# FFN gate/up weight split: one ring slot in four takes its low part from a ScalarE negation and an accumulating GpSimd DMA

A Trainium2 kernel in raw Bass, reviewed for correctness before it was run.

## The reference

~~~python
import jax, jax.numpy as jnp
from jax import lax
import numpy as np
D_MODEL = 2048
BATCH = 1
SEQ = 256
DEPTH = 2
N_MIXERS = 2
N_GLA_LAYERS = (DEPTH + 1) // 2
N_FOX_LAYERS = DEPTH // 2
GLA_HEADS = 4
GLA_KEY_DIM = D_MODEL // 2
GLA_VAL_DIM = D_MODEL
GLA_HEAD_K = GLA_KEY_DIM // GLA_HEADS
GLA_HEAD_V = GLA_VAL_DIM // GLA_HEADS
GLA_GATE_RANK = 16
GLA_GATE_TEMP = 16.0
GLA_CHUNK = 64
GLA_IN = 2 * GLA_KEY_DIM + 2 * GLA_VAL_DIM + GLA_GATE_RANK
FOX_HEAD_DIM = 128
FOX_HEADS = D_MODEL // FOX_HEAD_DIM
FOX_BLOCK = 128
FOX_IN = 4 * D_MODEL + FOX_HEADS
D_FF = ((8 * D_MODEL + 2) // 3 + 255) // 256 * 256
RMS_EPS = 1e-6
kernel_name = "hybrid_gla_fox_interleaved"
def rms_norm(x, g):
    xf = x.astype(jnp.float32)
    y = xf * lax.rsqrt(jnp.mean(xf * xf, axis=-1, keepdims=True) + RMS_EPS)
    return (y * g.astype(jnp.float32)).astype(x.dtype)
def gla_mixer(h, w_in, w_g2, b_g2, o_gain, w_o):
    B, S, _ = h.shape
    H, HK, HV, C = GLA_HEADS, GLA_HEAD_K, GLA_HEAD_V, GLA_CHUNK
    proj = h @ w_in
    q, k, v, r, g_lr = jnp.split(
        proj, [GLA_KEY_DIM, 2 * GLA_KEY_DIM, 2 * GLA_KEY_DIM + GLA_VAL_DIM,
               2 * GLA_KEY_DIM + 2 * GLA_VAL_DIM], axis=-1)
    log_a = jax.nn.log_sigmoid((g_lr @ w_g2 + b_g2).astype(jnp.float32)) / GLA_GATE_TEMP
    def heads(t, dh):
        return t.reshape(B, S, H, dh).transpose(0, 2, 1, 3).astype(jnp.float32)
    q = heads(q, HK) * (HK ** -0.5)
    k = heads(k, HK)
    v = heads(v, HV)
    la = heads(log_a, HK)
    nc = S // C
    def chunks(t):
        return t.reshape(B, H, nc, C, t.shape[-1]).transpose(2, 0, 1, 3, 4)
    qc, kc, vc = chunks(q), chunks(k), chunks(v)
    bc = jnp.cumsum(chunks(la), axis=-2)
    causal = jnp.tril(jnp.ones((C, C), dtype=bool))
    def step(state, inp):
        q_i, k_i, v_i, b_i = inp
        diff = b_i[:, :, :, None, :] - b_i[:, :, None, :, :]
        decay = jnp.exp(jnp.where(causal[:, :, None], diff, -jnp.inf))
        attn = jnp.einsum('bhtk,bhsk,bhtsk->bhts', q_i, k_i, decay)
        o = attn @ v_i + jnp.einsum('bhtk,bhkv->bhtv', q_i * jnp.exp(b_i), state)
        b_last = b_i[:, :, -1:, :]
        state = (jnp.exp(b_last[:, :, 0, :])[..., None] * state
                 + jnp.einsum('bhsk,bhsv->bhkv', k_i * jnp.exp(b_last - b_i), v_i))
        return state, o
    state0 = jnp.zeros((B, H, HK, HV), jnp.float32)
    _, o = lax.scan(step, state0, (qc, kc, vc, bc))
    o = o.transpose(1, 0, 3, 2, 4).reshape(B, S, H, HV)
    o = rms_norm(o, o_gain).reshape(B, S, GLA_VAL_DIM).astype(h.dtype)
    return (o * jax.nn.silu(r)) @ w_o
def fox_mixer(h, w_in, b_f, q_gain, k_gain, w_o):
    B, S, _ = h.shape
    H, HD, BLK = FOX_HEADS, FOX_HEAD_DIM, FOX_BLOCK
    proj = h @ w_in
    q, k, v, f_lr, og = jnp.split(
        proj, [D_MODEL, 2 * D_MODEL, 3 * D_MODEL, 3 * D_MODEL + H], axis=-1)
    q = rms_norm(q.reshape(B, S, H, HD), q_gain).transpose(0, 2, 1, 3)
    k = rms_norm(k.reshape(B, S, H, HD), k_gain).transpose(0, 2, 1, 3)
    v = v.reshape(B, S, H, HD).transpose(0, 2, 1, 3)
    log_f = jax.nn.log_sigmoid((f_lr + b_f).astype(jnp.float32))
    c = jnp.cumsum(log_f.transpose(0, 2, 1), axis=-1)
    scale = HD ** -0.5
    nb = S // BLK
    q_blocks = q.reshape(B, H, nb, BLK, HD).transpose(2, 0, 1, 3, 4)
    cq_blocks = c.reshape(B, H, nb, BLK).transpose(2, 0, 1, 3)
    key_pos = jnp.arange(S)
    def block(args):
        qb, cqb, i = args
        q_pos = i * BLK + jnp.arange(BLK)
        logits = jnp.einsum('bhqd,bhkd->bhqk', qb, k).astype(jnp.float32) * scale
        logits = logits + (cqb[..., None] - c[:, :, None, :])
        logits = jnp.where(key_pos[None, :] <= q_pos[:, None], logits, -jnp.inf)
        p = jax.nn.softmax(logits, axis=-1)
        return jnp.einsum('bhqk,bhkd->bhqd', p.astype(v.dtype), v)
    o = lax.map(block, (q_blocks, cq_blocks, jnp.arange(nb)))
    o = o.transpose(1, 0, 3, 2, 4).reshape(B, S, D_MODEL)
    return (o * jax.nn.sigmoid(og)) @ w_o
def swiglu(h, w_gate, w_up, w_down):
    return (jax.nn.silu(h @ w_gate) * (h @ w_up)) @ w_down
def setup_inputs(seed: int = 0) -> dict:
    key = jax.random.key(seed)
    ks = jax.random.split(key, 17)
    f32 = jnp.float32
    def nrm(k, shape, scale):
        return jax.random.normal(k, shape, f32) * scale
    D = D_MODEL
    return {
        "x": nrm(ks[0], (BATCH, SEQ, D), 1.0),
        "norm_mix": 1.0 + nrm(ks[1], (DEPTH, D), 0.02),
        "norm_ffn": 1.0 + nrm(ks[2], (DEPTH, D), 0.02),
        "gla_w_in": nrm(ks[3], (N_GLA_LAYERS, D, GLA_IN), D ** -0.5),
        "gla_w_g2": nrm(ks[4], (N_GLA_LAYERS, GLA_GATE_RANK, GLA_KEY_DIM), GLA_GATE_RANK ** -0.5),
        "gla_b_g2": nrm(ks[5], (N_GLA_LAYERS, GLA_KEY_DIM), 0.02),
        "gla_o_gain": 1.0 + nrm(ks[6], (N_GLA_LAYERS, GLA_HEAD_V), 0.02),
        "gla_w_o": nrm(ks[7], (N_GLA_LAYERS, GLA_VAL_DIM, D), GLA_VAL_DIM ** -0.5),
        "fox_w_in": nrm(ks[8], (N_FOX_LAYERS, D, FOX_IN), D ** -0.5),
        "fox_b_f": 1.0 + nrm(ks[9], (N_FOX_LAYERS, FOX_HEADS), 0.1),
        "fox_q_gain": 1.0 + nrm(ks[10], (N_FOX_LAYERS, FOX_HEAD_DIM), 0.02),
        "fox_k_gain": 1.0 + nrm(ks[11], (N_FOX_LAYERS, FOX_HEAD_DIM), 0.02),
        "fox_w_o": nrm(ks[12], (N_FOX_LAYERS, D, D), D ** -0.5),
        "ffn_w_gate": nrm(ks[13], (DEPTH, D, D_FF), D ** -0.5),
        "ffn_w_up": nrm(ks[14], (DEPTH, D, D_FF), D ** -0.5),
        "ffn_w_down": nrm(ks[15], (DEPTH, D_FF, D), D_FF ** -0.5),
    }
def reference(x, norm_mix, norm_ffn, gla_w_in, gla_w_g2, gla_b_g2, gla_o_gain, gla_w_o,
              fox_w_in, fox_b_f, fox_q_gain, fox_k_gain, fox_w_o,
              ffn_w_gate, ffn_w_up, ffn_w_down):
    for i in range(DEPTH):
        h = rms_norm(x, norm_mix[i])
        j = i // N_MIXERS
        if i % N_MIXERS == 0:
            mix = gla_mixer(h, gla_w_in[j], gla_w_g2[j], gla_b_g2[j], gla_o_gain[j], gla_w_o[j])
        else:
            mix = fox_mixer(h, fox_w_in[j], fox_b_f[j], fox_q_gain[j], fox_k_gain[j], fox_w_o[j])
        x = x + mix
        h = rms_norm(x, norm_ffn[i])
        x = x + swiglu(h, ffn_w_gate[i], ffn_w_up[i], ffn_w_down[i])
    return x
_drawn_inputs = setup_inputs
def setup_inputs(seed=0):
    import zlib
    import numpy as np
    out = dict(_drawn_inputs(seed))
    spreads = {}
    factors = {'norm_ffn': 3.019,
     'gla_b_g2': 8.0,
     'gla_o_gain': 4.389,
     'fox_b_f': 36.2,
     'fox_q_gain': 32.992,
     'fox_k_gain': 34.592}
    for name, (base, spread) in spreads.items():
        noise = np.random.default_rng([zlib.crc32(name.encode()), seed]).standard_normal(out[name].shape)
        drawn = base * np.exp(spread * noise) if base else spread * noise
        out[name] = __import__('jax').numpy.asarray(drawn.astype(out[name].dtype))
    for name, factor in factors.items():
        out[name] = (out[name] * factor).astype(out[name].dtype)
    return out
~~~

## The kernel before

This version passed the check below.

Parts that the change does not touch are left out, as marked.

~~~python
from contextlib import ExitStack
import numpy as np
import concourse.bass as bass
from concourse import mybir
F32 = mybir.dt.float32
F32R = mybir.dt.float32r
U32 = mybir.dt.uint32
ALU = mybir.AluOpType
ACT = mybir.ActivationFunctionType
AX = mybir.AxisListType
P = 128
Q = 32
SLOTS = 4
KC_CHUNK = 2
N = 512
TB = 2
LEVELS = (64, 32, 16, 8, 4, 2, 1)
NEG = -3.0e38
EPS = 1e-6
class Lin:
    def __init__(self, base, per=0, reg=None):
        self.base, self.per, self.reg = base, per, reg
# ... lines 23 to 30 left out
    def v(self):
        return self.base if self.reg is None else self.reg * self.per + self.base
def wait(eng, sem, count):
    if count.reg is not None or count.base > 0:
        eng.wait_ge(sem, count.v)
def build(nc, x, norm_mix, norm_ffn, gla_w_in, gla_w_g2, gla_b_g2, gla_o_gain, gla_w_o,
          fox_w_in, fox_b_f, fox_q_gain, fox_k_gain, fox_w_o, w_gate, w_up, w_down, out):
    S, D = x.shape[1], x.shape[2]
    KC = D // P
    DT = D // N
    CH = KC // KC_CHUNK
    DFF = w_gate.shape[2]
    FT = DFF // N
    HC = DFF // P
    HCH = HC // KC_CHUNK
    R = gla_w_g2.shape[1]
    KD = gla_w_g2.shape[2]
    GF = KD // P
    HV = gla_o_gain.shape[1]
    GH = D // HV
    FPH = GF // GH
    HD = fox_q_gain.shape[1]
    FH = D // HD
    QT = KD // N
    assert S == TB * P and HV == N and HD == P and R == FH == 16
    C = {}
# ... lines 57 to 63 left out
    G = {}
# ... lines 65 to 69 left out
    C_GV = C["gla_in"] + 2 * QT * CH
    C_FV = C["fox_in"] + 2 * DT * CH
    ctx = ExitStack()
    with ctx:
        def sb(name, shape, dt=F32):
            return ctx.enter_context(nc.sbuf_tensor(name, shape, dt))
        def sem(name):
            return ctx.enter_context(nc.semaphore(name))
        ALIGN = 2048
        sb("pad", [P, (-(-(-nc.sbuf_base // 32) * 32)) % ALIGN // 4])
        xres = sb("xres", [P, TB, D])
        xt_hi = sb("xt_hi", [P, KC, S], F32R)
        xt_lo = sb("xt_lo", [P, KC, S], F32R)
        raw = sb("raw", [P, SLOTS, KC_CHUNK * N])
        w_hi = sb("w_hi", [P, SLOTS, KC_CHUNK * N], F32R)
        w_lo = sb("w_lo", [P, SLOTS, KC_CHUNK * N], F32R)
        stage = sb("stage", [P, TB, N])
        act = sb("act", [P, TB, N])
        ident = sb("ident", [P, P])
        flip = sb("flip", [P, P])
        masks = sb("masks", [P, len(LEVELS) + 1, P])
        grow = sb("grow", [84, P])
        gcol = sb("gcol", [P, 84])
        b_f = sb("b_f", [FH, 1])
        ones = sb("ones", [P, R])
# ... lines 95 to 109 left out
        room = [0]
        def at(name, shape, offset, dt=F32):
            size = 4 * int(np.prod(shape[1:]))
            room[0] = max(room[0], offset + size)
            return nc.alloc_sbuf_tensor_at(name, shape, dt, offset=base + offset)
        K = 1024
# ... lines 116 to 130 left out
        NW = Q + R
        NCOLS = KC * NW + P - NW
# ... lines 133 to 156 left out
        c_dram = nc.dram_tensor("minus_c", [FH, S], F32, kind="Internal").ap()
        acc = ctx.enter_context(nc.psum_tensor("acc", [P, 2, TB, N], F32))
        tp = ctx.enter_context(nc.psum_tensor("tp", [P, 4, S], F32))
        wk = ctx.enter_context(nc.psum_tensor("wk", [P, 2, N], F32))
# ... lines 161 to 190 left out
        o_mm, o_out, o_sq, o_rstd = sem("o_product"), sem("o_out"), sem("o_squared"), sem("o_rstd")
        head_sum, head_rstd = sem("head_sums"), sem("head_rstd")
        fqk_staged, fqk_turned, k_scaled = sem("fox_qk_staged"), sem("fox_qk_turned"), sem("fox_k_scaled")
        c_ready, c_stored, bias_landed, bias_ready = (sem("minus_c_ready"), sem("minus_c_stored"),
                                                      sem("bias_landed"), sem("bias_ready"))
        qk_mm, prob_done, max_done, prob_turned, pT_done = (sem("logits"), sem("prob_done"), sem("max_done"),
                                                            sem("prob_turned"), sem("prob_T_done"))
        neg_made = sem("causal_mask_made")
        fv_done, og_done, pv_mm, rec_done = sem("fox_v_done"), sem("og_done"), sem("pv_product"), sem("rec_done")
        block = ctx.enter_context(nc.Block())
        GAIN_MIX0, GAIN_MIX1, GAIN_FFN0, GAIN_FFN1, GAIN_O, BIAS_G, GAIN_QK = 0, 16, 32, 48, 64, 68, 76
        ROW_LOADS = 5
        @block.sync
        def _(sp):
            def load(src, row, col, c, j):
                slot = j % SLOTS
                wait(sp, lo_done, c + (j - SLOTS + 1))
                sp.dma_start(
                    raw[:, slot, :].rearrange("p (k n) -> p k n", n=N),
                    src[row:row + KC_CHUNK * P, bass.ds(col, N) if not isinstance(col, int) else slice(col, col + N)]
                    .rearrange("(k p) n -> p k n", p=P)).then_inc(landed[slot], 16)
            def project(src, col0, tiles, c0):
                with sp.Fori(0, tiles // 2) as i:
                    for j in range(2 * CH):
                        load(src, j % CH * KC_CHUNK * P, i * (2 * N) + (col0 + j // CH * N),
                             Lin(c0, 2 * CH, i), j)
            def swiglu(layer, c_up, c_down):
                with sp.Fori(0, FT) as i:
                    for j in range(2 * CH):
                        load((w_gate, w_up)[j // CH][layer], j % CH * KC_CHUNK * P, i * N,
                             Lin(c_up, 2 * CH, i), j)
                with sp.Fori(0, DT // 2) as i:
                    for j in range(2 * HCH):
                        load(w_down[layer], j % HCH * KC_CHUNK * P, i * (2 * N) + j // HCH * N,
                             Lin(c_down, 2 * HCH, i), j)
            def load_x(h):
                s = slice(h * KC_CHUNK * P, (h + 1) * KC_CHUNK * P)
                sp.dma_start(xres[:, :, s], x[0, :, s].rearrange("(b p) n -> p b n", p=P)) \
                    .then_inc(x_landed[h], 16)
            x_before = {0: (0,), 1: (1,), 2: (2,), 3: (3,), 4: (4, 5), 5: (6,), 6: (7,)}
# ... lines 231 to 241 left out
            for b in range(TB):
                sp.wait_ge(staged, G["ffn1"] + FT + DT + b)
                sp.dma_start(out[0, b * P:(b + 1) * P, (DT - 1) * N:DT * N], stage[:, b, :]).then_inc(last_stored, 16)
            sp.wait_ge(last_stored, 16 * TB)
        @block.tensor
        def _(pe):
            def turn(n, second=ident):
                wait(pe, tp_hi, n)
                wait(pe, tp_lo, n)
                wait(pe, staged, n + 1)
                for kk in range(N // P):
                    for b in range(TB):
                        last = pe.transpose(tp[:, kk, b * P:(b + 1) * P], stage[:, b, kk * P:(kk + 1) * P],
                                            (second if b else ident)[:, :])
                last.then_inc(turned, 1)
            def tile(pair, c, off, hi, lo, chunks=CH, turn_n=None, mid=None, before=None, ready=None,
                     rows_first=False, second=ident):
                for j in range(chunks):
                    if before is not None:
                        before(j)
                    if ready is not None and j == chunks - 2:
                        pe.wait_ge(tp_hi, ready)
                        pe.wait_ge(tp_lo, ready)
                    if j == 4:
                        if turn_n is not None:
                            turn(turn_n, second)
                        if mid is not None:
                            mid()
                    if j == 6 and turn_n is not None:
                        wait(pe, tp_hi, turn_n + 1)
                        wait(pe, tp_lo, turn_n + 1)
                    slot = (c.base + off + j) % SLOTS
                    wait(pe, lo_done, c + (off + j + 1))
                    order = [(r, b) for r in range(KC_CHUNK) for b in range(TB)]
                    if rows_first and j == chunks - 1:
# ... lines 277 to 303 left out
                last.then_inc(row_done, 1)
            def out_and_ffn(c_o, g_o, c_up, g_up, c_down, g_down, second):
                for t in range(DT):
                    tile(t % 2, Lin(c_o), t * CH, yt_hi, yt_lo, turn_n=Lin(g_o - 1) if t == 0 else None,
                         second=second)
                tile(0, Lin(c_up), 0, xt_hi, xt_lo, turn_n=Lin(g_up - 1))
                tile(1, Lin(c_up), CH, xt_hi, xt_lo)
                with pe.Fori(1, FT) as i:
                    cc = Lin(c_up, 2 * CH, i)
                    tile(0, cc, 0, xt_hi, xt_lo)
                    tile(1, cc, CH, xt_hi, xt_lo)
                pe.wait_ge(tp_hi, g_up + FT - 1)
                pe.wait_ge(tp_lo, g_up + FT - 1)
                for t in range(DT):
                    tile(t % 2, Lin(c_down), t * HCH, ht_hi, ht_lo, HCH,
                         ready=g_up + FT if t == 0 else None, rows_first=g_down is None and t == DT - 1)
            def half_turn(h):
                if h >= 2:
                    pe.wait_ge(half_hi, h - 1)
                    pe.wait_ge(half_lo, h - 1)
# ... lines 324 to 344 left out
            def first_turns(j):
                if j == 3:
                    pe.wait_ge(gains_ready, 1)
                    pe.wait_ge(rows_landed, 16 * ROW_LOADS)
                    pe.transpose(wk[:, 0, 0:84], grow[:, :], ident[0:84, 0:84]).then_inc(rows_turned, 1)
                if 1 <= j < CH - 1:
                    half_turn(j + 1)
                pe.wait_ge(half_hi, j + 1)
                pe.wait_ge(half_lo, j + 1)
            def flip_rstd():
                pe.wait_ge(rstd_ready, 1)
                pe.matmul(wk[:, 1, 0:TB], flip[:, :], rstd[:, 0, :], start=True, stop=True).then_inc(rstd_flipped, 1)
            levels = ["diag", "far"] + list(LEVELS)
            def z_product(half):
# ... lines 359 to 425 left out
            def logits(h0):
                for h in (h0, h0 + 1):
# ... lines 428 to 436 left out
                    pe.matmul(wk[:, h % 2, P:3 * P], fqk[:, h, P:S], fqk[:, FH + h, :], start=True,
                              stop=True).then_inc(qk_mm, 1)
            def prob_turn(h0):
                for h in (h0, h0 + 1):
# ... lines 441 to 479 left out
        def _(ac):
            chain = [0]
            def link(ins):
                ins.then_inc(act_chain, 1)
                chain[0] += 1
                ac.wait_ge(act_chain, chain[0])
            def hi(c, j):
                slot = (c.base + j) % SLOTS
                cj = c + j
                wait(ac, landed[slot], cj.rounds() * 16 + 16)
                wait(ac, chunk_used, cj + (1 - SLOTS))
                nc.scalar.activation(w_hi[:, slot, :], raw[:, slot, :], ACT.Copy).then_inc(hi_done, 1)
            def tile(c, off, empty, turned_tile=None, mid=None, chunks=CH, after_8=None, swapped_tile=None):
                for j in range(3):
                    hi(c, off + j)
                if empty is not None:
                    empty()
                for j in range(3, 7):
                    hi(c, off + j)
                if turned_tile is not None:
                    turned_tile()
                if mid is not None:
                    mid()
                hi(c, off + 7)
                if swapped_tile is not None:
                    swapped_tile()
                if chunks > CH:
                    if after_8 is not None:
                        after_8()
                    long_tail(c, off)
            def long_tail(c, off):
                with ac.Fori(0, 3) as i:
                    for j in range(SLOTS):
                        hi(Lin(c.base + off + 8, SLOTS, i), j)
# ... lines 514 to 525 left out
            def turn_x(n, gain, t, src=tp):
# ... lines 527 to 531 left out
                last.then_inc(tp_hi, 1)
            def turn_h(n, t):
                wait(ac, turned, n + 1)
                nc.scalar.activation(ht_hi[:, bass.ds(t.v * 4, 4), :] if t.reg is not None
                                     else ht_hi[:, 4 * t.base:4 * t.base + 4, :],
                                     hraw[:, :, :], ACT.Copy).then_inc(tp_hi, 1)
            def turn_y(n, t, gain):
                ac.wait_ge(turned, n + 1)
                if gain is None:
                    nc.scalar.activation(yt_hi[:, 4 * t:4 * t + 4, :], tp[:, :, :], ACT.Copy).then_inc(tp_hi, 1)
                    return
                for kk in range(4):
                    last = nc.scalar.activation(yt_hi[:, 4 * t + kk, :], tp[:, kk, :], ACT.Copy,
                                                scale=gcol[:, gain + kk:gain + kk + 1])
                last.then_inc(tp_hi, 1)
            def scaled(dst, pair, used, scale, func, done, free=None):
                wait(ac, chunk_used, used)
                if free is not None:
                    wait(ac, turned, free)
                for b in range(TB):
                    last = nc.scalar.activation(dst(b), acc[:, pair, b, :], func,
                                                scale=scale[:, b:b + 1])
                last.then_inc(done, 1)
            def narrow_split(src, hl, which):
                ac.wait_ge(narrow_landed[which], 16)
                nc.scalar.activation(hl[:, :], src[:, :], ACT.Copy).then_inc(narrow_hi, 1)
            def narrow_read(which):
                ac.wait_ge(narrow_mm, which + 1)
                nc.scalar.activation(narrow[:, :], wk[0:R, 0, 0:S], ACT.Copy)
                nc.scalar.activation(narrow_low[:, :], wk[Q:Q + R, 0, 0:S], ACT.Copy).then_inc(narrow_out, 1)
            def out_and_ffn(c_o, g_o, c_up, g_up, c_down, g_down, norm, first, first_turn, after):
                gain = (0, GAIN_FFN0, 0, GAIN_FFN1)[norm]
                for t in range(DT):
                    tile(Lin(c_o), t * CH, first if t == 0 else lambda: squares(g_o + t - 1, norm, t - 1),
                         first_turn if t == 0 else None,
                         swapped_tile=(lambda: turn_x(g_o + t - 1, gain, t - 1, hraw)) if t else None)
                def silu(i):
                    used = Lin(c_up + CH, 2 * CH, i) if i is not None else Lin(c_up + CH)
                    wait(ac, chunk_used, used)
                    wait(ac, staged, Lin(g_up, 1, i) if i is not None else Lin(g_up))
                    if i is None:
                        ac.wait_ge(rstd_ready, norm + 1)
                    for b in range(TB):
                        last = nc.scalar.activation(act[:, b, :], acc[:, 0, b, :], ACT.Silu,
                                                    scale=rstd[:, norm, b:b + 1])
                    last.then_inc(gate_done, 1)
                tile(Lin(c_up), 0, lambda: squares(g_o + 3, norm, 3), lambda: turn_x(g_o + 3, gain, 3))
                tile(Lin(c_up), CH, lambda: silu(None))
                with ac.Fori(1, FT) as i:
                    cc = Lin(c_up, 2 * CH, i)
                    tile(cc, 0, None)
                    tile(cc, CH, lambda: silu(i), lambda: turn_h(Lin(g_up - 1, 1, i), Lin(-1, 1, i)))
                for t in range(DT):
                    if g_down is None and t:
                        tile(Lin(c_down), t * HCH, None, chunks=HCH)
                    elif t == 0:
                        tile(Lin(c_down), 0, None, chunks=HCH,
                             after_8=lambda: turn_h(Lin(g_up + FT - 1), Lin(FT - 1)))
                    else:
                        tile(Lin(c_down), t * HCH, lambda: squares(g_down + t - 1, after, t - 1), chunks=HCH,
                             swapped_tile=lambda: turn_x(g_down + t - 1, (GAIN_MIX0, 0, GAIN_MIX1, 0)[after], t - 1,
# ... lines 593 to 633 left out
            def gla_rstd():
                ac.wait_ge(rstd_ready, 1)
                ac.wait_ge(rstd_flipped, 1)
                nc.scalar.activation(grstd[:, 0:1], rstd[:, 0, 0:1], ACT.Copy)
                nc.scalar.activation(grstd[:, 1:2], wk[:, 1, 1:2], ACT.Copy).then_inc(grstd_ready, 1)
                ac.wait_ge(grstd_ready, 1)
                nc.scalar.activation(qrstd[:, :], grstd[:, :], ACT.Copy, scale=(KD // GH) ** -0.5) \
# ... lines 641 to 650 left out
            def gate_weights():
                ac.wait_ge(small_landed, 64)
                nc.scalar.activation(w_g2s[:, :], w_g2[:, :], ACT.Copy).then_inc(g2_hi, 1)
            def z_read(half):
                ac.wait_ge(z_mm, half + 1)
# ... lines 656 to 660 left out
            def gate_exp():
                ac.wait_ge(z_abs, 2)
                nc.scalar.activation(absz[:, :, :], absz[:, :, :], ACT.Exp, scale=-1.0).then_inc(e_done, 1)
            def gate_ln():
                ac.wait_ge(u_done, 1)
# ... lines 666 to 733 left out
            def stage_heads(t):
                wait(ac, head_rstd, t + 1)
                wait(ac, fqk_turned, t)
                for b in range(TB):
                    for hh in range(4):
# ... lines 739 to 742 left out
            def scale_k(t):
# ... lines 744 to 747 left out
                s = fqk[:, 4 * t:4 * t + 4, :]
                nc.scalar.activation(s, s, ACT.Copy, scale=gqk[:, 0:1]).then_inc(k_scaled, 1)
            tile(Lin(cf), 0, lambda: squares(G["down0"] + 3, 2, 3),
                 lambda: turn_x(G["down0"] + 3, GAIN_MIX1, 3))
# ... lines 752 to 779 left out
            def prob_read(h0):
                for h in (h0, h0 + 1):
                    ac.wait_ge(prob_turned, h + 1)
                    src = tp[:, 2 * (h % 2):2 * (h % 2) + 2, :].rearrange("p a t -> p (a t)")
                    nc.scalar.activation(pT[:, h, :], src[:, 0:3 * P], ACT.Copy).then_inc(pT_done, 1)
            fy = G["fox_y"]
            jobs = {(0, 1): lambda: scale_k(2 * DT - 2), (1, 1): lambda: scale_k(2 * DT - 1)}
# ... lines 787 to 806 left out
            out_and_ffn(C["fox_o"], G["fox_o"], C["ffn1"], G["ffn1"], C["down1"], None, 3,
                        lambda: empty1(2 * DT - 1), lambda: turn_y(fy + 3, 3, None), None)
        @block.vector
        def _(ve):
            chain = [0]
            def link(ins):
                ins.then_inc(dve_chain, 1)
                chain[0] += 1
                ve.wait_ge(dve_chain, chain[0])
            def lo(c, j):
                slot = (c.base + j) % SLOTS
                wait(ve, hi_done, c + (j + 1))
                nc.vector.tensor_tensor(w_lo[:, slot, :], raw[:, slot, :], w_hi[:, slot, :].bitcast(F32),
                                        ALU.subtract).then_inc(lo_done, 1)
            def tile(c, off, empty=None, turned_tile=None, mid=None, chunks=CH, late=None, swaps=None, after_8=None,
                     swapped_tile=None):
                for j in range(8):
                    lo(c, off + j)
                    if j == 2 and empty is not None:
                        empty()
                    if j == 3 and late is not None:
                        late()
                    if j == 6 and turned_tile is not None:
                        turned_tile()
                    if j == 6 and mid is not None:
                        mid()
                    if swaps is not None:
# ... lines 834 to 844 left out
            def add_x(n, m, pair, used, t, saved):
# ... lines 846 to 851 left out
                nc.vector.tensor_tensor(stage[:, :, :], acc[:, pair, :, :], xres[:, :, t * N:(t + 1) * N],
                                        ALU.add).then_inc(staged, 1)
            def turn_x(n, gain, t, src=tp):
                ve.wait_ge(tp_hi, n + 1)
# ... lines 856 to 861 left out
            QUADS = [(i, j) for i in range(4) for j in range(4)]
            def swap_h(n, first, count):
                if first == 0:
                    wait(ve, staged, n + 1)
                    wait(ve, tp_hi, n)
                    wait(ve, tp_lo, n)
                src = stage[:, :, :].rearrange("p b (k c) -> p b k c", c=P)
                dst = hraw[:, :, :].rearrange("p k (b t) -> p b k t", t=P)
# ... lines 870 to 872 left out
                if first + count == len(QUADS):
                    last.then_inc(turned, 1)
            def turn_h(n, t):
                wait(ve, turned, n + 1)
                wait(ve, tp_hi, n + 1)
                s = bass.ds(t.v * 4, 4) if t.reg is not None else slice(4 * t.base, 4 * t.base + 4)
                nc.vector.tensor_tensor(ht_lo[:, s, :], hraw[:, :, :], ht_hi[:, s, :].bitcast(F32),
                                        ALU.subtract).then_inc(tp_lo, 1)
            def turn_y(n, t, gain):
                ve.wait_ge(tp_hi, n + 1)
                if gain is None:
                    nc.vector.tensor_tensor(yt_lo[:, 4 * t:4 * t + 4, :], tp[:, :, :],
                                            yt_hi[:, 4 * t:4 * t + 4, :].bitcast(F32),
                                            ALU.subtract).then_inc(tp_lo, 1)
                    return
                for kk in range(4):
# ... lines 889 to 893 left out
            def narrow_split(src, hl, which):
                ve.wait_ge(narrow_hi, which + 1)
                w, v = (t[:, 0:KC * NW].rearrange("p (k r) -> p k r", r=NW) for t in (src, hl))
                nc.vector.tensor_tensor(v[:, :, Q:Q + R], w[:, :, 0:R], v[:, :, 0:R].bitcast(F32),
                                        ALU.subtract).then_inc(narrow_lo, 1)
            def sum_narrow(which):
                ve.wait_ge(narrow_out, which + 1)
                nc.vector.tensor_tensor(narrow[:, :], narrow[:, :], narrow_low[:, :],
                                        ALU.add).then_inc(narrow_sum, 1)
                ve.wait_ge(narrow_sum, which + 1)
            def out_and_ffn(c_o, g_o, c_up, g_up, c_down, g_down, m, norm, first, first_turn, saved):
# ... lines 905 to 910 left out
                for t in range(1, DT):
                    tile(Lin(c_o), t * CH, lambda: add_o(t - 1), swaps=four_swaps(Lin(g_o + t - 1)),
                         swapped_tile=lambda: turn_x(g_o + t - 1, gain, t - 1, hraw))
                def hidden(i):
                    wait(ve, chunk_used, Lin(c_up + (i.base + 1) * 2 * CH, i.per * 2 * CH, i.reg))
                    wait(ve, gate_done, i + ((norm // 2) * FT + 1))
                    wait(ve, turned, i + g_up)
                    if i.reg is None and i.base == 0:
                        ve.wait_ge(squared, m + DT)
# ... lines 920 to 923 left out
                            out=stage[:, b, :], in0=acc[:, 1, b, :], scalar=rstd[:, norm, b:b + 1],
                            in1=act[:, b, :], op0=ALU.mult, op1=ALU.mult)
                    last.then_inc(staged, 1)
                tile(Lin(c_up), 0, lambda: add_o(3), lambda: turn_x(g_o + 3, gain, 3))
                tile(Lin(c_up), CH)
                def gate_swaps(n):
                    return lambda j: swap_h(n, 2 * (j - 3), 2) if j >= 3 else None
                def up_swaps(n):
                    return lambda j: swap_h(n, 10 + 2 * j, 2) if j < 3 else None
                tile(Lin(c_up), 2 * CH, lambda: hidden(Lin(0)), swaps=gate_swaps(Lin(g_up)))
                tile(Lin(c_up), 3 * CH, None, lambda: turn_h(Lin(g_up), Lin(0)), swaps=up_swaps(Lin(g_up)))
                with ve.Fori(2, FT) as i:
                    cc = Lin(c_up, 2 * CH, i)
                    n = Lin(g_up - 1, 1, i)
                    tile(cc, 0, lambda: hidden(Lin(-1, 1, i)), swaps=gate_swaps(n))
                    tile(cc, CH, None, lambda: turn_h(n, Lin(-1, 1, i)), swaps=up_swaps(n))
                for t in range(DT):
                    if t == 0:
                        n = Lin(g_up + FT - 1)
                        tile(Lin(c_down), 0, lambda: hidden(Lin(FT - 1)), chunks=HCH, swaps=four_swaps(n),
                             after_8=lambda: turn_h(n, Lin(FT - 1)))
                    elif g_down is None:
                        tile(Lin(c_down), t * HCH, lambda: last_x(t - 1), chunks=HCH)
                    else:
                        tile(Lin(c_down), t * HCH,
# ... lines 949 to 987 left out
            def narrow_T_read():
# ... lines 989 to 996 left out
                nc.vector.tensor_tensor(nrS[2 * Q:2 * Q + R, :], nrT[:, :], nrS[0:R, :].bitcast(F32),
                                        ALU.subtract).then_inc(nr_split, 1)
                ve.wait_ge(g2_hi, 1)
                s = slice(Q, Q + R)
                nc.vector.tensor_tensor(w_g2s[s, :], w_g2[s, :], w_g2s[s, :].bitcast(F32), ALU.subtract).then_inc(g2_lo, 1)
            def z_read(half):
                ve.wait_ge(z_mm, half + 1)
# ... lines 1004 to 1009 left out
            def gate_u():
                ve.wait_ge(e_done, 1)
                nc.vector.tensor_scalar(uu[:, :, :], absz[:, :, :], 1.0, None, ALU.add).then_inc(u_done, 1)
                ve.wait_ge(u_done, 1)
                nc.vector.scalar_tensor_tensor(out=bT[:, :, :], in0=uu[:, :, :], scalar=1.0, in1=absz[:, :, :],
                                               op0=ALU.subtract, op1=ALU.subtract).then_inc(u_done, 1)
            def gate_rest():
                ve.wait_ge(u_done, 2)
                ve.wait_ge(z_min, 2)
                nc.vector.tensor_tensor(minz[:, :, :], minz[:, :, :], bT[:, :, :], ALU.add).then_inc(la_done, 1)
            def running_sums():
                ve.wait_ge(la_done, 1)
# ... lines 1022 to 1152 left out
            def softmax_in(h0):
                for h in (h0, h0 + 1):
# ... lines 1155 to 1171 left out
                    nc.vector.tensor_reduce(pmax[:, h % 2, 1:2], p[:, P:3 * P], AX.X, ALU.max,
                                            negate=True).then_inc(max_done, 1)
            def reciprocals():
                ve.wait_ge(prob_done, FH)
# ... lines 1176 to 1206 left out
            def last_x(t):
                ve.wait_ge(chunk_used, C["down1"] + (t + 1) * HCH)
                if t == 0:
                    ve.wait_ge(turned, G["ffn1"] + FT)
                else:
                    ve.wait_ge(out_stored, 16 * t)
                nc.vector.tensor_tensor(stage[:, :, :], acc[:, t % 2, :, :], xres[:, :, t * N:(t + 1) * N],
                                        ALU.add).then_inc(staged, 1)
            out_and_ffn(C["fox_o"], G["fox_o"], C["ffn1"], G["ffn1"], C["down1"], None, 12, 3,
                        lambda: after1(2 * DT - 1), lambda: turn_y(fy + 3, 3, None), 8)
            last = slice((DT - 1) * N, DT * N)
            for b in range(TB):
# ... lines 1219 to 1223 left out
                nc.vector.tensor_tensor(stage[:, b, :], acc[:, (DT - 1) % 2, b, :], xres[:, b, last],
                                        ALU.add).then_inc(staged, 1)
        @block.gpsimd
        def _(po):
            chain = [0]
            def link(ins):
                ins.then_inc(pool_chain, 1)
                chain[0] += 1
                po.wait_ge(pool_chain, chain[0])
            def rsqrt(out_, v, size, tmp, done):
                w, y, t = tmp
# ... lines 1235 to 1240 left out
            def x_rstd(norm):
                po.wait_ge(squared, DT * (norm + 1))
                s = sumsq[:, norm, :, :]
                link(nc.gpsimd.tensor_tensor(s[:, :, 0:2], s[:, :, 0:2], s[:, :, 2:4], ALU.add))
                link(nc.gpsimd.tensor_tensor(s[:, :, 0], s[:, :, 0], s[:, :, 1], ALU.add))
                rsqrt(rstd[:, norm, :], s[:, :, 0], D, [psc[:, k, 0:TB] for k in range(3)], rstd_ready)
            def save(n, t):
                po.wait_ge(staged, n + 1)
                nc.gpsimd.tensor_copy(xres[:, :, t * N:(t + 1) * N], stage[:, :, :]).then_inc(x_saved, 1)
            link(nc.gpsimd.memset(ident[:, :], 0.0))
            nc.gpsimd.affine_select(out=ident[:, :], in_=ident[:, :], compare_op=ALU.not_equal, fill=1.0, base=0,
                                    pattern=[[-1, P]], channel_multiplier=1).then_inc(ident_made, 1)
            link(nc.gpsimd.memset(flip[:, :], 0.0))
            nc.gpsimd.affine_select(out=flip[:, :], in_=flip[:, :], compare_op=ALU.not_equal, fill=1.0, base=1 - P,
                                    pattern=[[1, P]], channel_multiplier=1).then_inc(flip_made, 1)
            nc.gpsimd.memset(wn[:, :], 0.0).then_inc(pad_made, 1)
            nc.gpsimd.memset(w_g2[:, :], 0.0).then_inc(g2_zero, 1)
            nc.gpsimd.memset(nrS[:, :].bitcast(F32), 0.0).then_inc(g2_zero, 1)
            link(nc.gpsimd.memset(nhalf[:, :], -0.5))
# ... lines 1260 to 1274 left out
            nc.gpsimd.memset(a1[:, :, :], 0.0).then_inc(a_zero, 1)
            po.wait_ge(b_done, 1)
            nc.gpsimd.tensor_tensor(dec[:, :, 0:P], bT[:, :, P - 1:P].to_broadcast([P, GF, P]), bT[:, :, 0:P],
                                    ALU.subtract).then_inc(d_done, 1)
            for m, h in enumerate(LEVELS):
                po.wait_ge(fac_done, m + 1)
                for b in range(TB):
                    b4 = bT[:, :, b * P:(b + 1) * P].rearrange("p f (g two h) -> p f g two h", two=2, h=h)
# ... lines 1283 to 1285 left out
                    nc.gpsimd.tensor_tensor(d4[:, :, :, 0, :], ref, b4[:, :, :, 0, :], ALU.subtract)
                    last = nc.gpsimd.tensor_tensor(d4[:, :, :, 1, :], b4[:, :, :, 1, :], ref, ALU.subtract)
                last.then_inc(d_done, 1)
            for h in range(GH):
                po.wait_ge(o_out, h + 1)
                rsqrt(ohr[:, h, :], hsum[:, 0:TB], HV, [psc[:, k, 0:TB] for k in range(3)], o_rstd)
            for t in range(DT):
                save(G["gla_o"] + t, t)
            x_rstd(1)
            for t in range(DT):
                save(G["down0"] + t, t)
            po.wait_ge(chunk_used, C["fox_in"])
            nc.gpsimd.memset(fwn[:, :], 0.0).then_inc(pad_made, 1)
            x_rstd(2)
            link(nc.gpsimd.memset(masks[:, 0, :], 0.0))
            nc.gpsimd.affine_select(out=masks[:, 0, :], in_=masks[:, 0, :], compare_op=ALU.is_ge, fill=NEG, base=0,
                                    pattern=[[-1, P]], channel_multiplier=1).then_inc(neg_made, 1)
            def head_scales(t):
                po.wait_ge(head_sum, t + 1)
                rsqrt(hrstd[:, :], hsum[:, :], HD, [psc[:, k, :] for k in range(3)], pool_chain)
                chain[0] += 1
                po.wait_ge(pool_chain, chain[0])
                nc.gpsimd.tensor_tensor(hscale[:, :].rearrange("p (b h) -> p b h", h=4),
                                        hrstd[:, :].rearrange("p (b h) -> p b h", h=4),
# ... lines 1310 to 1315 left out
            for t in range(3):
                head_scales(t)
            po.wait_ge(narrow_T, 2)
            po.wait_ge(l_done, 2)
            link(nc.gpsimd.tensor_scalar(fz[:, 0, :], fz[:, 0, :], 0.0, None, ALU.min))
            link(nc.gpsimd.tensor_scalar(fz[:, 3, :], fz[:, 3, :], 1.0, None, ALU.subtract))
            link(nc.gpsimd.tensor_tensor(fz[:, 2, :], fz[:, 2, :], fz[:, 3, :], ALU.subtract))
            nc.gpsimd.tensor_tensor(fz[:, 0, :], fz[:, 0, :], fz[:, 4, :], ALU.subtract).then_inc(la_done, 1)
            head_scales(3)
            po.wait_ge(c_ready, 1)
            po.dma_start(c_dram, fz[:, 1, :]).then_inc(c_stored, 16)
            for g in range(DT):
                head_scales(4 + g)
                if g == 0:
                    po.wait_ge(c_stored, 16)
                spread_bias(g)
            po.wait_ge(bias_landed, 16 * DT)
            last_half = bias[:, :, P:S]
            nc.gpsimd.affine_select(out=last_half, in_=last_half, compare_op=ALU.is_ge, fill=NEG, base=0,
                                    pattern=[[0, FH], [-1, P]], channel_multiplier=1).then_inc(bias_ready, 1)
            for t in range(DT):
                save(G["fox_o"] + t, t)
            x_rstd(3)
            for t in range(DT - 1):
                po.wait_ge(staged, G["ffn1"] + FT + t + 1)
                po.dma_start(out[0, :, t * N:(t + 1) * N].rearrange("(b p) n -> p b n", p=P), stage[:, :, :]) \
                    .then_inc(out_stored, 16)
            po.wait_ge(out_stored, 16 * (DT - 1))
_INS = ['x', 'norm_mix', 'norm_ffn', 'gla_w_in', 'gla_w_g2', 'gla_b_g2', 'gla_o_gain', 'gla_w_o',
        'fox_w_in', 'fox_b_f', 'fox_q_gain', 'fox_k_gain', 'fox_w_o', 'ffn_w_gate', 'ffn_w_up', 'ffn_w_down']
def kernel(**inputs):
    import numpy as _np
    import concourse.bacc as _bacc
# ... lines 1349 to 1352 left out
    for name in _INS:
        a = _np.ascontiguousarray(inputs[name])
        arrays[f"in_{name}_dram"] = a
        args.append(nc.dram_tensor(f"in_{name}_dram", a.shape, _mybir.dt.from_np(a.dtype), kind="ExternalInput").ap())
    args.append(nc.dram_tensor("out_0_dram", inputs["x"].shape, _mybir.dt.float32, kind="ExternalOutput").ap())
# ... lines 1358 to 1361 left out
~~~

## The change

The gate and up projections split every fp32 weight chunk into a rounded high part and a remainder, and VectorE made all the remainders. From the second FFN tile on, the chunk in the last ring slot has ScalarE write the negated high part into `w_lo`, and a GpSimd DMA with `accum_op=ALU.add` adds the raw weights, which leaves the remainder there. VectorE skips that chunk and raises `lo_done` by two on the chunk before it. Two new semaphores, `minus_hi` and `lo_added`, order ScalarE, the DMA, TensorE and the next load of the slot.

~~~diff
--- before.py
+++ after.py
@@ -81,8 +81,9 @@
         xt_hi = sb("xt_hi", [P, KC, S], F32R)
         xt_lo = sb("xt_lo", [P, KC, S], F32R)
         raw = sb("raw", [P, SLOTS, KC_CHUNK * N])
         w_hi = sb("w_hi", [P, SLOTS, KC_CHUNK * N], F32R)
+        w_lo_at = nc.sbuf_base
         w_lo = sb("w_lo", [P, SLOTS, KC_CHUNK * N], F32R)
         stage = sb("stage", [P, TB, N])
         act = sb("act", [P, TB, N])
         ident = sb("ident", [P, P])
@@ -196,8 +197,14 @@
         qk_mm, prob_done, max_done, prob_turned, pT_done = (sem("logits"), sem("prob_done"), sem("max_done"),
                                                             sem("prob_turned"), sem("prob_T_done"))
         neg_made = sem("causal_mask_made")
         fv_done, og_done, pv_mm, rec_done = sem("fox_v_done"), sem("og_done"), sem("pv_product"), sem("rec_done")
+        minus_hi, lo_added = sem("minus_high_made"), sem("low_added")
+        w_lo32 = nc.alloc_sbuf_tensor_at("w_lo_sum", [P, SLOTS, KC_CHUNK * N], F32, offset=w_lo_at)
+        LAST = SLOTS - 1
+        ROUNDS = 2 * CH // SLOTS
+        def added(layer, i, j):
+            return Lin((layer * (FT - 1) - 1) * ROUNDS + j // SLOTS + 1, ROUNDS, i) * 16
         block = ctx.enter_context(nc.Block())
         GAIN_MIX0, GAIN_MIX1, GAIN_FFN0, GAIN_FFN1, GAIN_O, BIAS_G, GAIN_QK = 0, 16, 32, 48, 64, 68, 76
         ROW_LOADS = 5
         @block.sync
@@ -214,12 +221,15 @@
                     for j in range(2 * CH):
                         load(src, j % CH * KC_CHUNK * P, i * (2 * N) + (col0 + j // CH * N),
                              Lin(c0, 2 * CH, i), j)
             def swiglu(layer, c_up, c_down):
-                with sp.Fori(0, FT) as i:
+                for i in range(FT):
                     for j in range(2 * CH):
+                        if j % SLOTS == LAST and (i, j) >= (1, 2 * SLOTS - 1):
+                            sp.wait_ge(lo_added, 16 * ((layer * (FT - 1) + i - 1) * ROUNDS + j // SLOTS))
                         load((w_gate, w_up)[j // CH][layer], j % CH * KC_CHUNK * P, i * N,
-                             Lin(c_up, 2 * CH, i), j)
+                             Lin(c_up + 2 * CH * i), j)
+                sp.wait_ge(lo_added, 16 * (layer + 1) * (FT - 1) * ROUNDS)
                 with sp.Fori(0, DT // 2) as i:
                     for j in range(2 * HCH):
                         load(w_down[layer], j % HCH * KC_CHUNK * P, i * (2 * N) + j // HCH * N,
                              Lin(c_down, 2 * HCH, i), j)
@@ -254,10 +264,12 @@
                         last = pe.transpose(tp[:, kk, b * P:(b + 1) * P], stage[:, b, kk * P:(kk + 1) * P],
                                             (second if b else ident)[:, :])
                 last.then_inc(turned, 1)
             def tile(pair, c, off, hi, lo, chunks=CH, turn_n=None, mid=None, before=None, ready=None,
-                     rows_first=False, second=ident):
+                     rows_first=False, second=ident, by_dma=None):
                 for j in range(chunks):
+                    if by_dma is not None and j % SLOTS == LAST:
+                        wait(pe, lo_added, by_dma(off + j))
                     if before is not None:
                         before(j)
                     if ready is not None and j == chunks - 2:
                         pe.wait_ge(tp_hi, ready)
@@ -309,10 +321,11 @@
                 tile(0, Lin(c_up), 0, xt_hi, xt_lo, turn_n=Lin(g_up - 1))
                 tile(1, Lin(c_up), CH, xt_hi, xt_lo)
                 with pe.Fori(1, FT) as i:
                     cc = Lin(c_up, 2 * CH, i)
-                    tile(0, cc, 0, xt_hi, xt_lo)
-                    tile(1, cc, CH, xt_hi, xt_lo)
+                    by_dma = lambda j: added(int(g_down is None), i, j)
+                    tile(0, cc, 0, xt_hi, xt_lo, by_dma=by_dma)
+                    tile(1, cc, CH, xt_hi, xt_lo, by_dma=by_dma)
                 pe.wait_ge(tp_hi, g_up + FT - 1)
                 pe.wait_ge(tp_lo, g_up + FT - 1)
                 for t in range(DT):
                     tile(t % 2, Lin(c_down), t * HCH, ht_hi, ht_lo, HCH,
@@ -488,20 +501,28 @@
                 cj = c + j
                 wait(ac, landed[slot], cj.rounds() * 16 + 16)
                 wait(ac, chunk_used, cj + (1 - SLOTS))
                 nc.scalar.activation(w_hi[:, slot, :], raw[:, slot, :], ACT.Copy).then_inc(hi_done, 1)
-            def tile(c, off, empty, turned_tile=None, mid=None, chunks=CH, after_8=None, swapped_tile=None):
+            def minus(c, j):
+                if j % SLOTS == LAST:
+                    nc.scalar.activation(w_lo[:, LAST, :], raw[:, LAST, :], ACT.Copy, scale=-1.0).then_inc(minus_hi, 1)
+            def tile(c, off, empty, turned_tile=None, mid=None, chunks=CH, after_8=None, swapped_tile=None,
+                     by_dma=False):
                 for j in range(3):
                     hi(c, off + j)
                 if empty is not None:
                     empty()
                 for j in range(3, 7):
                     hi(c, off + j)
+                    if by_dma:
+                        minus(c, j)
                 if turned_tile is not None:
                     turned_tile()
                 if mid is not None:
                     mid()
                 hi(c, off + 7)
+                if by_dma:
+                    minus(c, 7)
                 if swapped_tile is not None:
                     swapped_tile()
                 if chunks > CH:
                     if after_8 is not None:
@@ -578,10 +599,10 @@
                 tile(Lin(c_up), 0, lambda: squares(g_o + 3, norm, 3), lambda: turn_x(g_o + 3, gain, 3))
                 tile(Lin(c_up), CH, lambda: silu(None))
                 with ac.Fori(1, FT) as i:
                     cc = Lin(c_up, 2 * CH, i)
-                    tile(cc, 0, None)
-                    tile(cc, CH, lambda: silu(i), lambda: turn_h(Lin(g_up - 1, 1, i), Lin(-1, 1, i)))
+                    tile(cc, 0, None, by_dma=True)
+                    tile(cc, CH, lambda: silu(i), lambda: turn_h(Lin(g_up - 1, 1, i), Lin(-1, 1, i)), by_dma=True)
                 for t in range(DT):
                     if g_down is None and t:
                         tile(Lin(c_down), t * HCH, None, chunks=HCH)
                     elif t == 0:
@@ -812,17 +833,20 @@
             def link(ins):
                 ins.then_inc(dve_chain, 1)
                 chain[0] += 1
                 ve.wait_ge(dve_chain, chain[0])
-            def lo(c, j):
+            def lo(c, j, chunks=1):
                 slot = (c.base + j) % SLOTS
                 wait(ve, hi_done, c + (j + 1))
                 nc.vector.tensor_tensor(w_lo[:, slot, :], raw[:, slot, :], w_hi[:, slot, :].bitcast(F32),
-                                        ALU.subtract).then_inc(lo_done, 1)
+                                        ALU.subtract).then_inc(lo_done, chunks)
             def tile(c, off, empty=None, turned_tile=None, mid=None, chunks=CH, late=None, swaps=None, after_8=None,
-                     swapped_tile=None):
+                     swapped_tile=None, by_dma=False):
                 for j in range(8):
-                    lo(c, off + j)
+                    if not by_dma:
+                        lo(c, off + j)
+                    elif j % SLOTS != LAST:
+                        lo(c, off + j, 2 if j % SLOTS == LAST - 1 else 1)
                     if j == 2 and empty is not None:
                         empty()
                     if j == 3 and late is not None:
                         late()
@@ -929,15 +953,15 @@
                 def gate_swaps(n):
                     return lambda j: swap_h(n, 2 * (j - 3), 2) if j >= 3 else None
                 def up_swaps(n):
                     return lambda j: swap_h(n, 10 + 2 * j, 2) if j < 3 else None
-                tile(Lin(c_up), 2 * CH, lambda: hidden(Lin(0)), swaps=gate_swaps(Lin(g_up)))
-                tile(Lin(c_up), 3 * CH, None, lambda: turn_h(Lin(g_up), Lin(0)), swaps=up_swaps(Lin(g_up)))
+                tile(Lin(c_up), 2 * CH, lambda: hidden(Lin(0)), swaps=gate_swaps(Lin(g_up)), by_dma=True)
+                tile(Lin(c_up), 3 * CH, None, lambda: turn_h(Lin(g_up), Lin(0)), swaps=up_swaps(Lin(g_up)), by_dma=True)
                 with ve.Fori(2, FT) as i:
                     cc = Lin(c_up, 2 * CH, i)
                     n = Lin(g_up - 1, 1, i)
-                    tile(cc, 0, lambda: hidden(Lin(-1, 1, i)), swaps=gate_swaps(n))
-                    tile(cc, CH, None, lambda: turn_h(n, Lin(-1, 1, i)), swaps=up_swaps(n))
+                    tile(cc, 0, lambda: hidden(Lin(-1, 1, i)), swaps=gate_swaps(n), by_dma=True)
+                    tile(cc, CH, None, lambda: turn_h(n, Lin(-1, 1, i)), swaps=up_swaps(n), by_dma=True)
                 for t in range(DT):
                     if t == 0:
                         n = Lin(g_up + FT - 1)
                         tile(Lin(c_down), 0, lambda: hidden(Lin(FT - 1)), chunks=HCH, swaps=four_swaps(n),
@@ -1246,8 +1270,12 @@
                 rsqrt(rstd[:, norm, :], s[:, :, 0], D, [psc[:, k, 0:TB] for k in range(3)], rstd_ready)
             def save(n, t):
                 po.wait_ge(staged, n + 1)
                 nc.gpsimd.tensor_copy(xres[:, :, t * N:(t + 1) * N], stage[:, :, :]).then_inc(x_saved, 1)
+            def add_low(layer):
+                for k in range((FT - 1) * ROUNDS):
+                    po.wait_ge(minus_hi, layer * (FT - 1) * ROUNDS + k + 1)
+                    po.dma_start(w_lo32[:, LAST, :], raw[:, LAST, :], accum_op=ALU.add).then_inc(lo_added, 16)
             link(nc.gpsimd.memset(ident[:, :], 0.0))
             nc.gpsimd.affine_select(out=ident[:, :], in_=ident[:, :], compare_op=ALU.not_equal, fill=1.0, base=0,
                                     pattern=[[-1, P]], channel_multiplier=1).then_inc(ident_made, 1)
             link(nc.gpsimd.memset(flip[:, :], 0.0))
@@ -1291,8 +1319,9 @@
                 rsqrt(ohr[:, h, :], hsum[:, 0:TB], HV, [psc[:, k, 0:TB] for k in range(3)], o_rstd)
             for t in range(DT):
                 save(G["gla_o"] + t, t)
             x_rstd(1)
+            add_low(0)
             for t in range(DT):
                 save(G["down0"] + t, t)
             po.wait_ge(chunk_used, C["fox_in"])
             nc.gpsimd.memset(fwn[:, :], 0.0).then_inc(pad_made, 1)
@@ -1335,8 +1364,9 @@
                                     pattern=[[0, FH], [-1, P]], channel_multiplier=1).then_inc(bias_ready, 1)
             for t in range(DT):
                 save(G["fox_o"] + t, t)
             x_rstd(3)
+            add_low(1)
             for t in range(DT - 1):
                 po.wait_ge(staged, G["ffn1"] + FT + t + 1)
                 po.dma_start(out[0, :, t * N:(t + 1) * N].rearrange("(b p) n -> p b n", p=P), stage[:, :, :]) \
                     .then_inc(out_stored, 16)
~~~

## The check

The check is the build for the chip, then a run in the instruction-level simulator with its race detector on. The run must end, and the outputs must be finite and agree with the reference within bounds. The ways it can end:

A. it passes
B. a data race: two accesses to the same memory (SBUF, PSUM or DRAM) that nothing orders, a PSUM bank conflict among them
C. a semaphore race: a wait that different increments can meet, or an increment or clear that is not ordered with a wait and can change what the wait sees
D. deadlock or hang: instructions wait on each other for ever, whether the build finds the cycle, the simulator stops, or the run times out
E. NaN or inf turns up in an output or on the way
F. wrong values: finite, but they differ from the reference by more than the check allows
G. a read of memory that was never written or still holds another tile's data, or an access out of bounds
H. the build refuses the kernel: no space, an operand or instruction that the hardware rules do not allow, or a check of the builder such as low-precision accumulation
I. the chip stops the program with an error

## The review, before the run

Constants: CH = 8, SLOTS = 4, ROUNDS = 4, FT = 11 and HCH = 22. Each layer therefore makes 10 · 4 = 40 adds. Every chunk base is a multiple of 4, so `j % SLOTS == LAST` always names slot 3.

**`raw[:, LAST]`.** SP writes it; ScalarE (`hi`, `minus`) and the DMA read it. VectorE's count no longer covers the DMA's read, so SP adds a wait.
- At (1,7) it asks for 16·1. At (2,3) it asks for 16·4, which is the add of (1,15).
- At (1,3) the previous user is a VectorE chunk, and `lo_done` suffices.
- Before the down loads it waits for 640, or 1280 in layer 1. Safe.

**`w_lo[:, LAST]`.** ScalarE writes it, the DMA updates it and TensorE reads it.
- `minus` has no wait of its own. It follows `hi` of the same chunk, which waited on `chunk_used` for chunk n−4.
- TensorE consumed n−4 only after `lo_added`, so the old DMA has ended too.
- The DMA follows `po.wait_ge(minus_hi, layer * (FT - 1) * ROUNDS + k + 1)`, and `minus` increments `minus_hi` 40 times per layer.
- The first down chunk in slot 3 returns to VectorE. Its `hi_done` wait inherits the same `chunk_used` chain.

**`w_hi` of slot 3.** `lo_done` can now reach n+1 before `hi(n)` has run, so `lo_done` alone would not protect this read. TensorE also waits `lo_added`. That follows `minus`, which follows `hi` on the same in-order engine.

**`lo_added` values on TensorE.** `added(0, 1, 3)` is (−4 + 0 + 1 + 4)·16 = 16, and j = 15 gives 64. Layer 1 at i = 1, j = 3 gives (36 + 1 + 4)·16 = 656, which is add 41. The base is negative in layer 0, but i starts at 1.

**Shared DMA semaphore.** The Trainium skill's DMA page warns that two DMAs in flight on one semaphore can satisfy a wait early. Here add k+1 needs `minus` k+1, which needs `chunk_used`, which needs TensorE past `lo_added` for add k. The adds never overlap.

**`lo_done`.** VectorE's +1, +1, +2 keeps four per round. A slot-2 load waits for m+3 and passes at m+4, after the slot-2 subtract. The totals at the start of the down projection are unchanged.

**Deadlock.** GpSimd enters `add_low` after the saves and `x_rstd`, which the first FFN tile needs. No engine needs other GpSimd work until the down projection. `minus` for j = 3 comes before ScalarE's `turned_tile` wait. SP waits only on older adds. No cycle found.

**Numerics.** Rounding to nearest is symmetric, so the Copy with `scale=-1.0` into F32R gives −`w_hi`. Adding raw in fp32 is exact, and the remainder should be short enough for the reduced format. The result should match the old subtraction.

**Build.** The Trainium skill's DMA page allows accumulation only on the GpSimd path, which is used. It also treats a float32r destination as a cast; the F32 alias `w_lo32` avoids that. The alias takes `w_lo_at = nc.sbuf_base` just before `w_lo`, after tensors whose sizes are multiples of 2048 bytes, so it coincides with `w_lo` if `sbuf_base` is the running allocation pointer. The unused `pad` computation suggests that it is. Shapes match, and the destination is written before it is accumulated onto.

SP's loop is now static, and `load` already takes an integer column. `Lin * 16` is already used through `rounds() * 16`.

**Least trusted.** The first is `.then_inc(lo_done, chunks)` with 2 on a compute instruction, since the Trainium skill's overview says compute semaphores step by 1. The second is the F32 alias feeding an F32R matmul. The second is the F32 alias feeding an F32R matmul, though `nrS` is already cleared through an F32 view of an F32R tensor.

Chances: A 70%, B 6%, C 4%, D 3%, E 1%, F 3%, G 2%, H 10%, I 1%.

Forecast: A

## The result

The version read memory that it had not written, or went out of bounds.

~~~text
RuntimeError: Attempt to read data for sbuf tensor w_lo_sum_88 (id: 75) accessed memory that's potentially conflicting with
  - w_lo (line 75, 
~~~

## The repair

A later version passed the same check. Against the failing version:

~~~diff
--- before.py
+++ after.py
@@ -76,19 +76,18 @@
         def sem(name):
             return ctx.enter_context(nc.semaphore(name))
         ALIGN = 2048
         sb("pad", [P, (-(-(-nc.sbuf_base // 32) * 32)) % ALIGN // 4])
         xres = sb("xres", [P, TB, D])
         xt_hi = sb("xt_hi", [P, KC, S], F32R)
         xt_lo = sb("xt_lo", [P, KC, S], F32R)
         raw = sb("raw", [P, SLOTS, KC_CHUNK * N])
         w_hi = sb("w_hi", [P, SLOTS, KC_CHUNK * N], F32R)
-        w_lo_at = nc.sbuf_base
         w_lo = sb("w_lo", [P, SLOTS, KC_CHUNK * N], F32R)
         stage = sb("stage", [P, TB, N])
         act = sb("act", [P, TB, N])
         ident = sb("ident", [P, P])
         flip = sb("flip", [P, P])
         masks = sb("masks", [P, len(LEVELS) + 1, P])
         grow = sb("grow", [84, P])
         gcol = sb("gcol", [P, 84])
         b_f = sb("b_f", [FH, 1])
@@ -193,19 +192,18 @@
         head_sum, head_rstd = sem("head_sums"), sem("head_rstd")
         fqk_staged, fqk_turned, k_scaled = sem("fox_qk_staged"), sem("fox_qk_turned"), sem("fox_k_scaled")
         c_ready, c_stored, bias_landed, bias_ready = (sem("minus_c_ready"), sem("minus_c_stored"),
                                                       sem("bias_landed"), sem("bias_ready"))
         qk_mm, prob_done, max_done, prob_turned, pT_done = (sem("logits"), sem("prob_done"), sem("max_done"),
                                                             sem("prob_turned"), sem("prob_T_done"))
         neg_made = sem("causal_mask_made")
         fv_done, og_done, pv_mm, rec_done = sem("fox_v_done"), sem("og_done"), sem("pv_product"), sem("rec_done")
         minus_hi, lo_added = sem("minus_high_made"), sem("low_added")
-        w_lo32 = nc.alloc_sbuf_tensor_at("w_lo_sum", [P, SLOTS, KC_CHUNK * N], F32, offset=w_lo_at)
         LAST = SLOTS - 1
         ROUNDS = 2 * CH // SLOTS
         def added(layer, i, j):
             return Lin((layer * (FT - 1) - 1) * ROUNDS + j // SLOTS + 1, ROUNDS, i) * 16
         block = ctx.enter_context(nc.Block())
         GAIN_MIX0, GAIN_MIX1, GAIN_FFN0, GAIN_FFN1, GAIN_O, BIAS_G, GAIN_QK = 0, 16, 32, 48, 64, 68, 76
         ROW_LOADS = 5
         @block.sync
         def _(sp):
@@ -1268,19 +1266,19 @@
                 link(nc.gpsimd.tensor_tensor(s[:, :, 0:2], s[:, :, 0:2], s[:, :, 2:4], ALU.add))
                 link(nc.gpsimd.tensor_tensor(s[:, :, 0], s[:, :, 0], s[:, :, 1], ALU.add))
                 rsqrt(rstd[:, norm, :], s[:, :, 0], D, [psc[:, k, 0:TB] for k in range(3)], rstd_ready)
             def save(n, t):
                 po.wait_ge(staged, n + 1)
                 nc.gpsimd.tensor_copy(xres[:, :, t * N:(t + 1) * N], stage[:, :, :]).then_inc(x_saved, 1)
             def add_low(layer):
                 for k in range((FT - 1) * ROUNDS):
                     po.wait_ge(minus_hi, layer * (FT - 1) * ROUNDS + k + 1)
-                    po.dma_start(w_lo32[:, LAST, :], raw[:, LAST, :], accum_op=ALU.add).then_inc(lo_added, 16)
+                    po.dma_start(w_lo[:, LAST, :].bitcast(F32), raw[:, LAST, :], accum_op=ALU.add).then_inc(lo_added, 16)
             link(nc.gpsimd.memset(ident[:, :], 0.0))
             nc.gpsimd.affine_select(out=ident[:, :], in_=ident[:, :], compare_op=ALU.not_equal, fill=1.0, base=0,
                                     pattern=[[-1, P]], channel_multiplier=1).then_inc(ident_made, 1)
             link(nc.gpsimd.memset(flip[:, :], 0.0))
             nc.gpsimd.affine_select(out=flip[:, :], in_=flip[:, :], compare_op=ALU.not_equal, fill=1.0, base=1 - P,
                                     pattern=[[1, P]], channel_multiplier=1).then_inc(flip_made, 1)
             nc.gpsimd.memset(wn[:, :], 0.0).then_inc(pad_made, 1)
             nc.gpsimd.memset(w_g2[:, :], 0.0).then_inc(g2_zero, 1)
             nc.gpsimd.memset(nrS[:, :].bitcast(F32), 0.0).then_inc(g2_zero, 1)
~~~

## Which parts matter

Each of these was run through the same check:

- only the part of the repair at lines 1277 to 1277 (from `po.dma_start(w_lo32[:, LAST, :], raw[:, LAST, :], accum_op=ALU.add).th`) of the failing version: passed the check

## Why

The failing version gave the same bytes two tensor names. `w_lo` is the ring tensor. `w_lo32 = nc.alloc_sbuf_tensor_at("w_lo_sum", [P, SLOTS, KC_CHUNK * N], F32, offset=w_lo_at)` laid a second tensor over it to obtain an F32 destination.

The two names were then mixed within one chunk:
- ScalarE stores the negated high part through `w_lo[:, LAST, :]`.
- The DMA accumulates through the other name: `po.dma_start(w_lo32[:, LAST, :], raw[:, LAST, :], accum_op=ALU.add)`.
- TensorE consumes the chunk as part of `w_lo`.

An accumulating DMA reads its destination before it writes it; the Trainium skill's DMA page says so. That line is the only use of `w_lo32`, and its source is `raw`. The read of `w_lo_sum` in the message is therefore the accumulate's read of its own destination.

Nothing had been written through `w_lo_sum` by then. The bytes had been filled through `w_lo`, by VectorE's earlier subtractions and then by ScalarE's `minus`. The simulator tracks which tensor the bytes belong to, found them to be `w_lo`'s, and refused the read: "potentially conflicting with - w_lo".

The condition already holds at the first add. With k = 0 and layer = 0 it waits for `minus_hi` at 1. ScalarE raises that at i = 1, j = 3, because its first `by_dma` tile is at i = 1 and 3 is the first j with `j % SLOTS == LAST`. The printed message does not name the trip.

The repair replaces the destination by `w_lo[:, LAST, :].bitcast(F32)`. This is an F32 view of the same tensor, so ScalarE's write, the accumulate's read and write, and TensorE's read all carry one name. That one line alone passed the check. Removing `w_lo_at` and the `w_lo_sum` allocation is tidying: with only the line at 1277 changed, both declarations stayed in place, no instruction used `w_lo32`, and the check still passed. Declaring the overlap was therefore not the fault. Reading through it was.

No semaphore, count or wait changed between the two versions. The passing run shows that the check accepts the order of `minus`, the add and the matmul, and the arithmetic, as they already stood.

Whether the line cures a memory fault or only satisfies the checker depends on the address. The pad aims at a 2048-byte boundary. `xres`, `xt_hi`, `xt_lo`, `raw` and `w_hi` each take 16384 bytes per partition. If `nc.sbuf_base` is the next free address, `w_lo_at` is exactly where `w_lo` starts, the DMA touches the same bytes in both versions, and the change is only one of naming. The bitcast also removes the dependence on that address.

The evidence leaves this point open. The message is cut after its first entry, so it shows an overlap with `w_lo` but neither an exact match nor that `w_lo` was the only tensor listed.

## On a chip

If `w_lo_at` equals the start of `w_lo`, as the sizes in the code suggest, the DMA would hit the same bytes as the repaired one, so only the checker objects. This rests on the code and on the repair passing with the same waits; it was not run on a chip. Had the address been off, the add would have changed other bytes and left the remainder in `w_lo` wrong.

## The review in hindsight

The step that went wrong is "Shapes match, and the destination is written before it is accumulated onto." The bytes are written first, but only through `w_lo`. No line writes `w_lo32` before the accumulate reads it. The review worked out that the alias "coincides with `w_lo`" if `sbuf_base` is the running allocation pointer, and took equal addresses as enough, without asking which tensor the simulator would hold as owner of the bytes. A list of the uses of `w_lo32` would have shown a single line, whose first act is to read.

The alias was named among the least trusted places, but only for its dtype. The precedent cited there, "`nrS` is already cleared through an F32 view of an F32R tensor", is `nrS[:, :].bitcast(F32)`, a view of one tensor. It pointed to the form the repair uses and did not support a second allocation.

The semaphore counts, the slot reuse and the numerics were judged sound, and the repaired version passed with all of them unchanged. G was given 2%.

## What to carry to other kernels

When a change needs another dtype on an existing buffer, use a bitcast view of that tensor; here the simulator refused a read through a second allocation laid over the buffer. For every aliasing tensor, list its accesses and check that its own name writes the bytes before its own name reads them, with no write through another name in between. Count an accumulating DMA as a read of its destination as well as a write.
